# A change to a kernel

A Trainium2 kernel in Tile for eight cores. Each change is traced through the code before it is run; then its result is given, and at the end why.

## The inputs

From the reference program:

~~~python
D_MODEL = 2048
BATCH = 1
SEQ = 256
DEPTH = 2
CHUNK = 64
N_META = 16
Q_BLOCK = 128
N_MIXERS = 4
NORM_EPS = 1e-6
LN_EPS = 1e-5
SWA_HEADS = 32
SWA_KV_HEADS = 8
SWA_GROUP = SWA_HEADS // SWA_KV_HEADS
SWA_HEAD_DIM = D_MODEL // SWA_HEADS
SWA_WINDOW = 128
SWA_WINDOW_CHUNKS = SWA_WINDOW // CHUNK
DIFF_HEAD_DIM = 128
DIFF_HEADS = D_MODEL // (2 * DIFF_HEAD_DIM)
CONV_WIDTH = 31
MLA_HEADS = 16
MLA_Q_RANK = 512
MLA_KV_RANK = 512
MLA_NOPE_DIM = 128
MLA_ROPE_DIM = 64
MLA_V_DIM = 128
ROPE_THETA = 10000.0
D_FF = 4 * D_MODEL
N_SWA_LAYERS = (DEPTH + N_MIXERS - 1) // N_MIXERS
N_DIFF_LAYERS = (DEPTH + N_MIXERS - 2) // N_MIXERS
N_CONV_LAYERS = (DEPTH + N_MIXERS - 3) // N_MIXERS
N_MLA_LAYERS = (DEPTH + N_MIXERS - 4) // N_MIXERS
kernel_name = "hybrid_chunk_causal_interleaved_trunk"
~~~

The reference program's inputs, by name, type and shape, before any split over the cores:

~~~text
x: bfloat16 [1, 256, 2048]
meta_tokens: bfloat16 [16, 2048]
mix_pre_g: bfloat16 [2, 2048]
mix_post_g: bfloat16 [2, 2048]
ffn_pre_g: bfloat16 [2, 2048]
ffn_post_g: bfloat16 [2, 2048]
swa_w_in: bfloat16 [1, 2048, 3072]
swa_sinks: bfloat16 [1, 32]
swa_w_out: bfloat16 [1, 2048, 2048]
diff_w_in: bfloat16 [1, 2048, 6144]
diff_lam_q1: bfloat16 [1, 128]
diff_lam_k1: bfloat16 [1, 128]
diff_lam_q2: bfloat16 [1, 128]
diff_lam_k2: bfloat16 [1, 128]
diff_subln_g: bfloat16 [1, 256]
diff_w_out: bfloat16 [1, 2048, 2048]
conv_w_pw1: bfloat16 [0, 2048, 4096]
conv_b_pw1: bfloat16 [0, 4096]
conv_w_dw: bfloat16 [0, 31, 2048]
conv_b_dw: bfloat16 [0, 2048]
conv_ln_g: bfloat16 [0, 2048]
conv_ln_b: bfloat16 [0, 2048]
conv_w_pw2: bfloat16 [0, 2048, 2048]
conv_b_pw2: bfloat16 [0, 2048]
mla_w_in: bfloat16 [0, 2048, 1088]
mla_q_norm_g: bfloat16 [0, 512]
mla_kv_norm_g: bfloat16 [0, 512]
mla_w_uq: bfloat16 [0, 512, 3072]
mla_w_ukv: bfloat16 [0, 512, 4096]
mla_w_out: bfloat16 [0, 2048, 2048]
ffn_w1: bfloat16 [2, 2048, 8192]
ffn_w2: bfloat16 [2, 8192, 2048]
~~~

## The kernel

This version passes the check below. Parts that the changes do not touch are left out, as marked.

~~~python
import math
import concourse.bass as bass
import concourse.tile as tile
from concourse import mybir
from concourse.masks import make_identity
ALL = ("core_a", "core_b", "hbm")
BF = mybir.dt.bfloat16
F32 = mybir.dt.float32
HF = mybir.dt.float16
AF = mybir.ActivationFunctionType
ALU = mybir.AluOpType
AX = mybir.AxisListType
G8 = [list(range(8))]
D = 2048
KT = 16
NEG = -1e30
RMS_EPS = 1e-6
SUB_EPS = 1e-5
SC0 = 64 ** -0.5
SC1 = 128 ** -0.5
def input_shard_spec():
    return {
        "meta_tokens": (ALL, None),
        "swa_sinks": (None, ALL),
        "swa_w_out": (None, ALL, None),
        "diff_w_out": (None, ALL, None),
        "ffn_w1": (None, None, ALL),
        "ffn_w2": (None, ALL, None),
    }
def kernel(tc: tile.TileContext, ins: dict, outs: list) -> None:
# ... lines 31 to 33 left out
    PSUM = bass.MemoryType.PSUM
    pid_sp = nc.sync.partition_id()
    NT = [18, 16]
    TOK = [144, 128]
    GOFF = [0, 144]
    with (
        tc.tile_pool(name="const", bufs=1) as cp,
        tc.tile_pool(name="wts", bufs=1) as wp,
        tc.tile_pool(name="act", bufs=1) as ap,
        tc.tile_pool(name="tmp", bufs=2) as tp,
        tc.tile_pool(name="acc", bufs=4, space=PSUM) as accp,
        tc.tile_pool(name="ps", bufs=4, space=PSUM) as psp,
    ):
        def acc_tile():
            return accp.tile([128, 512], F32, name="acc", tag="acc")
        def ps_tile(dt=F32):
            return psp.tile([128, 512 if dt == F32 else 1024], dt, name="ps", tag="ps")
        chain = []
        def paced(dst, src, lim=3):
            d = nc.sync.dma_start(out=dst, in_=src)
            if len(chain) >= lim:
                tc.add_manual_dep(
                    d.ins,
                    chain[-lim].ins.name,
                    mybir.DependencyInfo(mybir.DependencyClass.Sync, mybir.DependencyReason.DATA),
                    reason="pace the weight loads",
                )
            chain.append(d)
            return d
        nc.scalar.preload_act_table_set("natural_log_exp_and_others")
        x = ins["x"]
        xt_ = ap.tile([128, 2304], BF, name="xt", tag="xh")
# ... lines 66 to 69 left out
        g1 = cp.tile([128, 128], BF, name="g1")
        for i, nm in enumerate(("mix_pre_g", "ffn_pre_g", "mix_post_g", "ffn_post_g")):
# ... lines 72 to 74 left out
        g2 = cp.tile([6, 128], BF, name="g2")
        nc.scalar.dma_start(out=g2[0:2, :], in_=ins["diff_subln_g"][:, :].rearrange("l (k p) -> (l k) p", p=128))
        for i, nm in enumerate(("diff_lam_q1", "diff_lam_k1", "diff_lam_q2", "diff_lam_k2")):
            nc.scalar.dma_start(out=g2[2 + i : 3 + i, :], in_=ins[nm][:, :])
        sink = cp.tile([128, 4], BF, name="sink")
        nc.scalar.dma_start(out=sink[:], in_=ins["swa_sinks"][0:1, :].to_broadcast([128, 4]))
        wqkv0 = wp.tile([128, KT, 448], BF, name="wqkv0")
# ... lines 82 to 87 left out
        def load_wout(l):
            t = wp.tile([128, 2, D], BF, name=f"wout{l}")
            src = ins[("swa_w_out", "diff_w_out")[l]][0].rearrange("(k p) n -> p k n", p=128)
            for c in range(4):
                paced(t[:, :, 512 * c : 512 * c + 512], src[:, :, 512 * c : 512 * c + 512])
            return t
        def load_w1(l):
            res = []
            src = ins["ffn_w1"][l].rearrange("(k p) n -> p k n", p=128)
            for c in range(4):
                t = wp.tile([128, KT, 256], BF, name=f"w1_{c}", tag=f"w1_{c}")
                for kq in range(4):
                    ks = slice(4 * kq, 4 * kq + 4)
                    paced(t[:, ks, :], src[:, ks, 256 * c : 256 * c + 256])
                res.append(t)
            return res
        def load_w2(l):
            res = []
            src = ins["ffn_w2"][l].rearrange("(k p) n -> p k n", p=128)
            for c in range(4):
                t = wp.tile([128, 8, 512], BF, name=f"w2_{c}", tag=f"w2_{c}")
                for kq in range(4):
                    ks = slice(2 * kq, 2 * kq + 2)
                    paced(t[:, ks, :], src[:, ks, 512 * c : 512 * c + 512])
                res.append(t)
            return res
        wout = [load_wout(0)]
        w1 = load_w1(0)
        w2 = load_w2(0)
        wd = []
        dsrc = ins["diff_w_in"][0].rearrange("(k p) n -> p k n", p=128)
        for c in range(3):
            wd.append(wp.tile([128, KT, 256], BF, name=f"wd{c}"))
# ... lines 121 to 125 left out
        identf = cp.tile([128, 128], F32, name="identf")
        make_identity(nc, identf[:])
        ident = cp.tile([128, 128], BF, name="ident")
        nc.vector.tensor_copy(ident[:], identf[:])
        identh = cp.tile([128, 128], HF, name="identh")
        nc.vector.tensor_copy(identh[:], identf[:])
        ones = cp.tile([128, 128], BF, name="ones")
        nc.vector.memset(ones[:], 1.0)
        onesf = cp.tile([128, 128], F32, name="onesf")
        nc.gpsimd.memset(onesf[:], 1.0)
        eps = cp.tile([128, 1], F32, name="eps")
        nc.vector.memset(eps[:], RMS_EPS)
        epss = cp.tile([128, 1], F32, name="epss")
        nc.vector.memset(epss[:], SUB_EPS)
        maskA = cp.tile([128, 144], BF, name="maskA")
        nc.gpsimd.memset(maskA[:], 0.0)
        nc.gpsimd.memset(maskA[0:64, :].rearrange("p (r t) -> p r t", t=18)[:, 4:8, 2:18], NEG)
        maskB = cp.tile([128, 208], BF, name="maskB")
# ... lines 144 to 146 left out
        maskB1 = cp.tile([128, 272], BF, name="maskB1")
# ... lines 148 to 151 left out
        gall = cp.tile([128, 8, KT], F32, name="gall")
        nc.vector.tensor_copy(gall[:].rearrange("p a k -> p (a k)"), gp[:, 0:128])
        MIX_PRE, FFN_PRE, MIX_POST, FFN_POST = 0, 2, 4, 6
        gp2 = ps_tile(BF)
        nc.tensor.transpose(gp2[:, 0:6], g2[:, :], ident[0:6, 0:6])
        gown = cp.tile([128, 6], F32, name="gown")
        nc.vector.tensor_copy(gown[:], gp2[:, 0:6])
        U = [ap.tile([128, 8, KT * NT[h]], HF, name=f"U{h}") for h in range(2)]
        FR = [[ap.tile([128, 8, 8 * NT[h]], BF, name=f"FR{h}_{p}") for p in range(2)] for h in range(2)]
        FP = [[ap.tile([128, 8, 8 * NT[h]], BF, name=f"FP{h}_{p}") for p in range(2)] for h in range(2)]
        H = [ap.tile([128, KT, NT[h]], F32, name=f"H{h}") for h in range(2)]
        RB = [ap.tile([128, 8, NT[h]], F32, name=f"RB{h}") for h in range(2)]
        kz = {}
        vt = {}
        kz["A"] = [ap.tile([128, 144], HF, name=f"kzA{i}") for i in range(2)]
        kz["B"] = [ap.tile([128, 208], HF, name=f"kzB{i}") for i in range(2)]
        vt["A"] = ap.tile([128, 144], HF, name="vtA")
        vt["B"] = ap.tile([128, 208], HF, name="vtB")
        VZ = {}
        for nm in ("A", "B"):
# ... lines 172 to 174 left out
            VZ[nm] = [ap.tile([128, 192], HF, name=f"VZ{nm}{i}") for i in range(2)]
# ... lines 176 to 184 left out
        def next_sem():
            s = cc.sems[sem_i[0]]
            sem_i[0] += 1
            return s
        def gather(dst, src):
            s = next_sem()
            inc = cc.remote_dma_broadcast_einops(dst, src, remote_sem=s, repeat="R p f -> S p R f")
            cc.wait_inc(s, inc, acquire=[dst])
        def scatter(dst, src):
            s = next_sem()
            inc = cc.remote_dma_broadcast_einops(dst, src, remote_sem=s, rearrange="R p S f -> S p R f")
            cc.wait_inc(s, inc, acquire=[dst])
        def bk(v, nt):
            return v.unsqueeze(2).to_broadcast([128, KT, nt])
        def bt(v, nt):
            return v.unsqueeze(1).to_broadcast([128, KT, nt])
        def ktv(t, nt):
            return t[:, 0 : KT * nt].rearrange("p (k t) -> p k t", t=nt)
        def col_ssq(parts, nt):
            sp = ps_tile()
            for i, v in enumerate(parts):
                k = v.shape[1]
                sq = tp.tile([128, KT, 18], F32, name="sq", tag="sq")
                sqv = sq[:].rearrange("p k t -> p (k t)")[:, 0 : k * nt].rearrange("p (k t) -> p k t", t=nt)
                nc.scalar.activation(sqv, v, AF.Square)
                ss = tp.tile([128, 18], F32, name="ss", tag="ss")
                nc.vector.tensor_reduce(ss[:, 0:nt], sqv.rearrange("p k t -> p t k"), AX.X, ALU.add)
                nc.tensor.matmul(sp[:, 0:nt], onesf[:], ss[:, 0:nt], start=(i == 0), stop=(i == len(parts) - 1))
            return sp[:, 0:nt]
        def pow_mean(sp, nt, power, name):
            ln = tp.tile([128, 18], F32, name="ln", tag="ln")
            nc.scalar.activation(ln[:, 0:nt], sp, AF.Ln, scale=1.0 / D, bias=eps[:])
            r = tp.tile([128, 18], F32, name=name, tag=name)
            nc.scalar.activation(r[:, 0:nt], ln[:, 0:nt], AF.Exp, scale=power)
            return r[:, 0:nt]
        def send_rb(h):
            nt = NT[h]
            rbs = tp.tile([128, 18], F32, name="rbs", tag="rbs")
            ln = tp.tile([128, 18], F32, name="ln", tag="ln")
            sp = col_ssq([H[h][:]], nt)
            nc.scalar.activation(ln[:, 0:nt], sp, AF.Ln, scale=1.0 / D, bias=eps[:])
            nc.scalar.activation(rbs[:, 0:nt], ln[:, 0:nt], AF.Exp, scale=-0.5)
            gather(RB[h][:], rbs[:, 0:nt])
        gpg = cp.tile([128, 3, KT], F32, name="gpg")
        for i, (a, b) in enumerate(((MIX_POST, FFN_PRE), (FFN_POST, MIX_PRE + 1), (MIX_POST + 1, FFN_PRE + 1))):
            nc.vector.tensor_tensor(gpg[:, i, :], gall[:, a, :], gall[:, b, :], ALU.mult)
        def own(h, nt, dt, gpost, gpre, gpgi, udt, r2=None):
            hv = H[h][:, :, NT[h] - nt : NT[h]]
            T = tp.tile([128, KT * 18], F32, name="T", tag=f"T{h}", bufs=1)
            Tv = ktv(T, nt)
            for p in range(2):
                fr = FR[h][p][:, :, 0 : 8 * nt]
                fr = fr if dt == BF else fr.bitcast(dt)
                t4 = tp.tile([128, 4, 144], F32, name="t4", tag="t4")
                v = t4[:, :, 0 : 8 * nt]
                nc.vector.tensor_tensor(v, fr[:, 0:4, :], fr[:, 4:8, :], ALU.add)
                nc.vector.tensor_tensor(v[:, 0:2, :], v[:, 0:2, :], v[:, 2:4, :], ALU.add)
                nc.vector.tensor_tensor(T[:, 8 * nt * p : 8 * nt * (p + 1)], v[:, 0, :], v[:, 1, :], ALU.add)
            sp = col_ssq([Tv[:, 0:8, :], Tv[:, 8:16, :]], nt)
            if gpgi is not None:
                gg = tp.tile([128, KT * 18], F32, name="gg", tag="gg")
                nc.vector.tensor_tensor(ktv(gg, nt), Tv, bk(gpg[:, gpgi, :], nt), ALU.mult)
                hg = tp.tile([128, KT * 18], F32, name="hg", tag="hg")
                nc.gpsimd.tensor_tensor(ktv(hg, nt), hv, bk(gall[:, gpre, :], nt), ALU.mult)
            if r2 is not None:
                s2 = tp.tile([128, 18], F32, name="s2", tag="s2")
                nc.vector.tensor_tensor(s2[:, 0:nt], sp, r2[1], ALU.mult)
                sp = s2[:, 0:nt]
            rp = pow_mean(sp, nt, -0.5, "rp")
            if r2 is not None:
                nc.vector.tensor_tensor(rp, rp, r2[0], ALU.mult)
            if gpgi is not None:
                us = tp.tile([128, KT * 18], udt, name="us", tag=f"us{h}", bufs=1)
                nc.vector.tensor_tensor(ktv(gg, nt), ktv(gg, nt), bt(rp, nt), ALU.mult)
                nc.vector.tensor_tensor(us[:, 0 : KT * nt], gg[:, 0 : KT * nt], hg[:, 0 : KT * nt], ALU.add)
                dst = U[h][:, :, 0 : KT * nt]
                gather(dst if udt == HF else dst.bitcast(udt), us[:, 0 : KT * nt])
            gt = tp.tile([128, KT * 18], F32, name="gt", tag="gt")
            nc.vector.tensor_tensor(ktv(gt, nt), Tv, bk(gall[:, gpost, :], nt), ALU.mult)
            nc.vector.tensor_tensor(ktv(gt, nt), ktv(gt, nt), bt(rp, nt), ALU.mult)
            return hv, gt
        def ffn_stats(h, nt, hv):
            sp = col_ssq([hv], nt)
            r2 = pow_mean(sp, nt, -1.0, f"r2_{h}")
            r4 = tp.tile([128, 18], F32, name="r4", tag=f"r4_{h}")
            nc.vector.tensor_tensor(r4[:, 0:nt], r2, r2, ALU.mult)
            return r2, r4[:, 0:nt]
        xp = ps_tile(BF)
        xpv = xp[:, 0 : KT * 34].rearrange("p (k t) -> p k t", t=34)
        for kt in range(KT):
            nc.tensor.transpose(xpv[:, kt, :], xt[:, 128 * kt : 128 * kt + 128], ident[0:34, 0:34])
        for h in range(2):
            nt = NT[h]
            src = xpv[:, :, 18 * h : 18 * h + nt]
            us = tp.tile([128, KT * 18], HF, name="us0", tag=f"us{h}", bufs=1)
            nc.vector.tensor_tensor(ktv(us, nt), src, bk(gall[:, MIX_PRE, :], nt), ALU.mult)
            gather(U[h][:, :, 0 : KT * nt], us[:, 0 : KT * nt])
            nc.scalar.copy(H[h][:], src)
        for h in range(2):
            send_rb(h)
        nc.gpsimd.tensor_copy(wqkv0[:, :, 384:448], wqkv0[:, :, 256:320])
        subg = cp.tile([128, 2], F32, name="subg")
        nc.vector.tensor_scalar_mul(subg[:], gown[:, 0:2], 1.0 - lambda_init)
        nsink = cp.tile([128, 4], F32, name="nsink")
        nc.vector.tensor_scalar_mul(nsink[:], sink[:], -1.0)
        psink = cp.tile([128, 4], F32, name="psink")
        nc.vector.tensor_copy(psink[:], sink[:])
        psinkm = cp.tile([128, 1], F32, name="psinkm")
        nsinkm = cp.tile([128, 1], F32, name="nsinkm")
# ... lines 294 to 296 left out
        lamv = cp.tile([128, 2], F32, name="lamv")
# ... lines 298 to 301 left out
        lame = cp.tile([128, 2], F32, name="lame")
        nc.scalar.activation(lame[:], lps[:, 0:2], AF.Exp)
        nlam = cp.tile([128, 1], F32, name="nlam")
        nc.vector.tensor_tensor(nlam[:], lame[:, 1:2], lame[:, 0:1], ALU.subtract)
        nc.vector.tensor_scalar_add(nlam[:], nlam[:], -lambda_init)
        def urhs(h, nt, kt, lo=0, dt=HF):
            v = U[h][:, :, 0 : KT * nt]
            if dt != HF:
                v = v.bitcast(dt)
            return v.rearrange("p r (k t) -> p r k t", t=nt)[:, :, kt, lo:nt]
        def mm16(acc, wt, c0, h, lo=0):
            a = acc.rearrange("p (r t) -> p r t", r=8)
            for kt in range(KT):
                nc.tensor.matmul(
                    a, wt[:, kt, c0 : c0 + 128], urhs(h, NT[h], kt, lo), start=(kt == 0), stop=(kt == KT - 1)
                )
        qs0 = [ap.tile([128, 2, TOK[h]], HF, name=f"qs0_{h}") for h in range(2)]
        osb = [ap.tile([128, 2, TOK[h]], HF, name=f"osb{h}") for h in range(2)]
        def r8(v):
            return v.rearrange("p (r t) -> p r t", r=8)
        def qkv0(h):
            n = TOK[h]
            nm = "AB"[h]
            ko = 0 if h == 0 else 80
            rb = RB[h]
            rbf = rb[:].rearrange("p r t -> p (r t)")
            a = acc_tile()
            mm16(a[:, 0:n], wqkv0, 256, h)
            nc.vector.tensor_tensor(kz[nm][0][0:64, ko : ko + n], a[0:64, 0:n], rbf[0:64, :], ALU.mult)
            nc.vector.tensor_tensor(vt[nm][64:128, ko : ko + n], a[64:128, 0:n], rbf[64:128, :], ALU.mult)
            a = acc_tile()
            mm16(a[:, 0:n], wqkv0, 320, h)
            nc.vector.tensor_tensor(kz[nm][1][64:128, ko : ko + n], a[64:128, 0:n], rbf[64:128, :], ALU.mult)
            for j in range(2):
                a = acc_tile()
                mm16(a[:, 0:n], wqkv0, 128 * j, h)
                if h == 0:
                    av = r8(a[:, 0:n])
                    nc.vector.tensor_tensor(r8(qs0[0][:, j, 16:144]), av[:, :, 2:18], rb[:, :, 2:18], ALU.mult)
                    nc.vector.tensor_tensor(r8(qs0[0][:, j, 0:16]), av[:, :, 0:2], rb[:, :, 0:2], ALU.mult)
                else:
                    nc.vector.tensor_tensor(qs0[1][:, j, :], a[:, 0:n], rbf, ALU.mult)
            if h == 0:
                for (dst, src, rows) in (
                    (kz["B"][0], kz["A"][0], slice(0, 64)),
                    (kz["B"][1], kz["A"][1], slice(64, 128)),
                    (vt["B"], vt["A"], slice(64, 128)),
                ):
                    sv = r8(src[rows, :])
                    nc.gpsimd.tensor_copy(r8(dst[rows, 0:16]), sv[:, :, 0:2])
                    nc.gpsimd.tensor_copy(
                        dst[rows, 16:80].rearrange("p (r t) -> p r t", r=4), sv[:, 4:8, 2:18]
                    )
        def vtrans0(nm, i, lo, kn):
            vp = ps_tile(HF)
            nc.tensor.transpose(vp[0:kn, 0:128], vt[nm][:, lo : lo + kn], identh[:])
            nc.vector.tensor_copy(VZ[nm][i][0:kn, 64:128], vp[0:kn, 64:128])
        def attn0(h):
            nm = "AB"[h]
            nk = 144 if h == 0 else 208
            k0 = 128 if h == 0 else 80
            k1 = nk - k0
            qc = slice(16, 144) if h == 0 else slice(0, 128)
            mask = maskA if h == 0 else maskB
            if h == 0:
                vtrans0(nm, 0, 0, k0)
            vtrans0(nm, 1, k0, k1)
            if h == 0:
                vtrans0("B", 0, 0, 80)
            rm = tp.tile([128, 4], F32, name="rm", tag="rm")
# ... lines 372 to 380 left out
            nm_t = tp.tile([128, 4], F32, name="nm", tag="nm")
            nc.vector.scalar_tensor_tensor(nm_t[:], rm[:], -SC0, nsink[:], ALU.mult, ALU.min)
            es = tp.tile([128, 4], F32, name="es", tag="es")
            nc.vector.tensor_tensor(es[:], nm_t[:], psink[:], ALU.add)
            nc.scalar.activation(es[:], es[:], AF.Exp)
            P = tp.tile([128, 4, 208], HF, name="P", tag="P")
            den = tp.tile([128, 4], F32, name="den", tag="den")
# ... lines 388 to 397 left out
            nc.vector.reciprocal(den[:], den[:])
            for hd in range(4):
                nc.vector.tensor_scalar_mul(P[:, hd, 0:nk], P[:, hd, 0:nk], den[:, hd : hd + 1])
            PT = []
            for lo, kn in ((0, k0), (k0, k1)):
                ptp = ps_tile(HF)
                for hd in range(4):
                    nc.tensor.transpose(ptp[0:kn, 128 * hd : 128 * hd + 128], P[:, hd, lo : lo + kn], identh[:])
                pt = tp.tile([128, 512], HF, name="PT", tag=f"PT{lo > 0}")
                nc.vector.tensor_copy(pt[0:kn, :], ptp[0:kn, 0:512])
                PT.append((pt, kn))
            op = ps_tile()
            for p in range(2):
                o = op[:, 128 * p : 128 * p + 128]
                idx = 0
                for ti, (pt, kn) in enumerate(PT):
                    for hh in range(2):
                        hd = 2 * p + hh
                        nc.tensor.matmul(
                            o,
                            VZ[nm][ti][0:kn, 64 - 64 * hh : 192 - 64 * hh],
                            pt[0:kn, 128 * hd : 128 * hd + 128],
                            start=(idx == 0),
                            stop=(idx == 3),
                        )
                        idx += 1
            if h == 1:
                nc.vector.tensor_copy(osb[1][:].rearrange("p j t -> p (j t)"), op[:, 0:256])
            else:
                for j in range(2):
                    nc.vector.tensor_copy(r8(osb[0][:, j, :])[:, :, 2:18], r8(op[:, 128 * j : 128 * j + 128]))
            if h == 0:
                mp = ps_tile()
                for hd in range(4):
                    nc.tensor.matmul(
                        mp[32 * hd : 32 * hd + 32, 0:16],
                        qs0[0][:, hd // 2, 0:32],
# ... lines 435 to 439 left out
                rmm = tp.tile([128, 1], F32, name="rmm", tag="rmm")
                nc.vector.tensor_reduce(rmm[:], mp[:, 0:16], AX.X, ALU.max)
                nc.vector.scalar_tensor_tensor(rmm[:], rmm[:], -SC0, nsinkm[:], ALU.mult, ALU.min)
                esm = tp.tile([128, 1], F32, name="esm", tag="esm")
                nc.vector.tensor_tensor(esm[:], rmm[:], psinkm[:], ALU.add)
                nc.scalar.activation(esm[:], esm[:], AF.Exp)
                Pm = tp.tile([128, 16], HF, name="Pm", tag="Pm")
                dm = tp.tile([128, 1], F32, name="dm", tag="dm")
                nc.scalar.activation(Pm[:], mp[:, 0:16], AF.Exp, bias=rmm[:], scale=SC0, accum_out=dm[:])
                nc.vector.tensor_tensor(dm[:], dm[:], esm[:], ALU.add)
                nc.vector.reciprocal(dm[:], dm[:])
                nc.vector.tensor_scalar_mul(Pm[:], Pm[:], dm[:])
                pmp = ps_tile(HF)
                nc.tensor.transpose(pmp[0:16, 0:128], Pm[:], identh[:])
                PmT = tp.tile([16, 128], HF, name="PmT", tag="PmT")
                nc.vector.tensor_copy(PmT[:], pmp[0:16, 0:128])
                om = ps_tile()
                for p in range(2):
                    for hh in range(2):
                        hd = 2 * p + hh
                        nc.tensor.matmul(
                            om[:, 16 * p : 16 * p + 16],
                            VZ["B"][0][0:16, 64 - 64 * hh : 192 - 64 * hh],
# ... lines 463 to 466 left out
                for j in range(2):
                    nc.vector.tensor_copy(r8(osb[0][:, j, :])[:, :, 0:2], r8(om[:, 16 * j : 16 * j + 16]))
        def pair_evac(a, n, nt, dst, m2, eng):
            for q in range(2):
                m = 2 * m2 + q
                o = dst[:, :, m * nt : (m + 1) * nt]
                v = r8(a[:, q * n : (q + 1) * n])
                if eng == 0:
                    nc.scalar.copy(o, v)
                else:
                    nc.vector.tensor_copy(o, v)
        def out_proj(l, h, nt):
            n = 8 * nt
            for p in range(2):
                dst = FP[h][p][:, :, 0 : 8 * nt].bitcast(HF)
                for m2 in range(4):
                    a = acc_tile()
                    for q in range(2):
                        m = 8 * p + 2 * m2 + q
                        for kt in range(2):
                            nc.tensor.matmul(
                                a[:, q * n : (q + 1) * n],
                                wout[l][:, kt, 128 * m : 128 * m + 128],
                                osb[h][:, kt, 0:n],
                                start=(kt == 0),
                                stop=(kt == 1),
                            )
                    pair_evac(a, n, nt, dst, m2, m2 % 2)
                scatter(FR[h][p][:, :, 0 : 8 * nt].bitcast(HF), dst)
        hid_ = ap.tile([128, 2304], BF, name="hid", tag="xh")
        hid = [hid_[:, 1152 * h : 1152 * (h + 1)].rearrange("p (i t) -> p i t", i=8) for h in range(2)]
        def ffn1(h, nt):
            n = 8 * nt
            for i2 in range(4):
                a = acc_tile()
                for q in range(2):
                    av = r8(a[:, q * n : (q + 1) * n])
                    for kt in range(KT):
                        nc.tensor.matmul(
                            av,
                            w1[i2][:, kt, 128 * q : 128 * q + 128],
                            urhs(h, nt, kt, dt=BF),
                            start=(kt == 0),
                            stop=(kt == KT - 1),
                        )
                rl = tp.tile([128, 288], F32, name="rl", tag="rl")
                nc.scalar.activation(rl[:, 0 : 2 * n], a[:, 0 : 2 * n], AF.Relu)
                rv = rl[:, 0 : 2 * n].rearrange("p (q t) -> p q t", q=2)
                nc.vector.tensor_tensor(hid[h][:, 2 * i2 : 2 * i2 + 2, 0:n], rv, rv, ALU.mult)
        def ffn2(h, nt, p):
            n = 8 * nt
            dst = FP[h][p][:, :, 0 : 8 * nt]
            for m2 in range(4):
                a = acc_tile()
                for q in range(2):
                    m = 8 * p + 2 * m2 + q
                    for i in range(8):
                        nc.tensor.matmul(
                            a[:, q * n : (q + 1) * n],
                            w2[m // 4][:, i, 128 * (m % 4) : 128 * (m % 4) + 128],
                            hid[h][:, i, 0:n],
                            start=(i == 0),
                            stop=(i == 7),
                        )
                pair_evac(a, n, nt, dst, m2, m2 % 2)
            scatter(FR[h][p][:, :, 0 : 8 * nt], dst)
        def after_mixer(l, h, nt):
            hv, gt = own(h, nt, HF, MIX_POST + l, FFN_PRE + l, 2 * l, BF)
            nc.vector.tensor_tensor(hv, hv, ktv(gt, nt), ALU.add)
            return ffn_stats(h, nt, hv)
        def after_ffn0(h, r2):
            nt = NT[h]
            hv, gt = own(h, nt, BF, FFN_POST, MIX_PRE + 1, 1, HF, r2)
            nc.vector.tensor_tensor(hv, hv, ktv(gt, nt), ALU.add)
            send_rb(h)
        K1 = ap.tile([128, 2, 272], HF, name="K1")
        V1 = [ap.tile([128, 256], HF, name=f"V1_{i}") for i in range(3)]
        qs1 = [ap.tile([128, 2, 128], HF, name=f"qs1_{h}") for h in range(2)]
        def qkv1(h):
            n = TOK[h]
            go = GOFF[h]
            rb = RB[h]
            rbf = rb[:].rearrange("p r t -> p (r t)")
            lo = NT[h] - 16
            for j in range(2):
                a = acc_tile()
                mm16(a[:, 0:n], wd[1], 128 * j, h)
                nc.vector.tensor_tensor(K1[:, j, go : go + n], a[:, 0:n], rbf, ALU.mult)
            for j in range(2):
                a = acc_tile()
                mm16(a[:, 0:128], wd[0], 128 * j, h, lo)
                nc.vector.tensor_tensor(r8(qs1[h][:, j, :]), r8(a[:, 0:128]), rb[:, :, lo:], ALU.mult)
            vT = tp.tile([128, 2, 144], HF, name="vT", tag="vT")
            for j in range(2):
                a = acc_tile()
                mm16(a[:, 0:n], wd[2], 128 * j, h)
                nc.vector.tensor_tensor(vT[:, j, 0:n], a[:, 0:n], rbf, ALU.mult)
            vp = ps_tile(HF)
            for j in range(2):
                nc.tensor.transpose(vp[:, 128 * j : 128 * j + 128], vT[:, j, 0:128], identh[:])
            nc.vector.tensor_copy(V1[0 if h == 0 else 2][:], vp[:, 0:256])
            if h == 0:
                vp = ps_tile(HF)
                for j in range(2):
                    nc.tensor.transpose(vp[0:16, 128 * j : 128 * j + 128], vT[:, j, 128:144], identh[:])
                nc.vector.tensor_copy(V1[1][0:16, :], vp[0:16, 0:256])
        def attn1(h):
            nk = 144 if h == 0 else 272
            mask = maskA if h == 0 else maskB1
            rm = tp.tile([128, 2], F32, name="rm1", tag="rm1")
            sps = []
            for i in range(2):
                sp = ps_tile()
                nc.tensor.matmul(sp[:, 0:nk], qs1[h][:, i, :], K1[:, i, 0:nk], start=True, stop=False)
                nc.tensor.matmul(sp[:, 0:nk], ident[:], mask[:, 0:nk], start=False, stop=True)
                nc.vector.tensor_reduce(rm[:, i : i + 1], sp[:, 0:nk], AX.X, ALU.max)
                sps.append(sp)
            nmt = tp.tile([128, 2], F32, name="nm1", tag="nm1")
            nc.vector.tensor_scalar_mul(nmt[:], rm[:], -SC1)
            P = tp.tile([128, 2, 272], F32, name="P1", tag="P")
            den = tp.tile([128, 2], F32, name="den1", tag="den1")
            for i in range(2):
                nc.scalar.activation(
                    P[:, i, 0:nk], sps[i][:, 0:nk], AF.Exp, bias=nmt[:, i : i + 1], scale=SC1, accum_out=den[:, i : i + 1]
                )
            nc.vector.reciprocal(den[:], den[:])
            nc.vector.tensor_tensor(den[:, 1:2], den[:, 1:2], nlam[:], ALU.mult)
            nc.vector.tensor_scalar_mul(P[:, 1, 0:nk], P[:, 1, 0:nk], den[:, 1:2])
            dif = tp.tile([128, 272], HF, name="dif", tag="dif")
            nc.vector.scalar_tensor_tensor(
                dif[:, 0:nk], P[:, 0, 0:nk], den[:, 0:1], P[:, 1, 0:nk], ALU.mult, ALU.add
            )
            ptp = ps_tile(HF)
            DT = tp.tile([128, 3, 128], HF, name="DT", tag="DT")
            tiles = [(0, 0, 128), (1, 128, 16)] + ([(2, 144, 128)] if h == 1 else [])
            for ti, lo, kn in tiles:
                nc.tensor.transpose(ptp[0:kn, 128 * ti : 128 * ti + 128], dif[:, lo : lo + kn], identh[:])
                nc.vector.tensor_copy(DT[0:kn, ti, :], ptp[0:kn, 128 * ti : 128 * ti + 128])
            op = ps_tile()
            opv = op[:, 0:256].rearrange("p (j t) -> p j t", j=2)
            for j in range(2):
                for x_, (ti, lo, kn) in enumerate(tiles):
                    nc.tensor.matmul(
                        opv[:, j, :],
                        V1[ti][0:kn, 128 * j : 128 * j + 128],
                        DT[0:kn, ti, :],
                        start=(x_ == 0),
                        stop=(x_ == len(tiles) - 1),
                    )
            sq = tp.tile([128, 2, 144], BF, name="sqa", tag="sqa")
            nc.scalar.activation(sq[:, :, 0:128], opv, AF.Square)
            sp = ps_tile()
            for j in range(2):
                nc.tensor.matmul(sp[:, 0:128], ones[:], sq[:, j, 0:128], start=(j == 0), stop=(j == 1))
            ln = tp.tile([128, 144], F32, name="lna", tag="lna")
            nc.scalar.activation(ln[:, 0:128], sp[:, 0:128], AF.Ln, scale=1.0 / 256, bias=epss[:])
            ro = tp.tile([128, 144], F32, name="ro", tag="ro")
            nc.scalar.activation(ro[:, 0:128], ln[:, 0:128], AF.Exp, scale=-0.5)
            for j in range(2):
                nc.vector.scalar_tensor_tensor(
                    osb[h][:, j, 0:128], opv[:, j, :], subg[:, j : j + 1], ro[:, 0:128], ALU.mult, ALU.mult
                )
        def final(h, r2):
            hv, gt = own(h, 16, BF, FFN_POST + 1, None, None, None, r2)
            ob = tp.tile([128, KT * 16], BF, name="ob", tag="ob")
            gv = ktv(gt, 16).rearrange("p (k e) t -> p e k t", e=2)
            hq = hv.rearrange("p (k e) t -> p e k t", e=2)
            obv = ob[:].rearrange("p (e k t) -> p e k t", e=2, t=16)
            for e in range(2):
                nc.vector.tensor_tensor(obv[:, e], hq[:, e], gv[:, e], ALU.add)
            tpz = ps_tile(BF)
            for e in range(2):
                nc.tensor.transpose(
                    tpz[:, 128 * e : 128 * e + 128],
                    ob[:, 128 * e : 128 * e + 128],
                    ident[:],
                )
            os_ = tp.tile([128, 256], BF, name="os_", tag="os_")
            nc.vector.tensor_copy(os_[:], tpz[:, 0:256])
            dst = U[h][:, :, 0:256].bitcast(BF)
            gather(dst, os_[:])
            ov = out[0, 128 * h : 128 * h + 128, :].rearrange("(r t) (k f) -> k t r f", t=16, f=256)
            for k in range(8):
                eng = nc.sync if k % 2 == 0 else nc.scalar
                eng.dma_start(out=ov[k], in_=dst[16 * k : 16 * k + 16, :, :])
        qkv0(0)
        attn0(0)
        qkv0(1)
        out_proj(0, 0, 18)
        attn0(1)
        r2 = [None, None]
        out_proj(0, 1, 16)
        r2[0] = after_mixer(0, 0, 18)
        ffn1(0, 18)
        ffn2(0, 18, 0)
        ffn2(0, 18, 1)
        r2[1] = after_mixer(0, 1, 16)
        ffn1(1, 16)
        w1 = load_w1(1)
        after_ffn0(0, r2[0])
        ffn2(1, 16, 0)
        ffn2(1, 16, 1)
        w2 = load_w2(1)
        qkv1(0)
        attn1(0)
        after_ffn0(1, r2[1])
        qkv1(1)
        out_proj(1, 0, 16)
        attn1(1)
        out_proj(1, 1, 16)
        r2[0] = after_mixer(1, 0, 16)
        ffn1(0, 16)
        ffn2(0, 16, 0)
        ffn2(0, 16, 1)
        r2[1] = after_mixer(1, 1, 16)
        ffn1(1, 16)
        final(0, r2[0])
        ffn2(1, 16, 0)
        ffn2(1, 16, 1)
        final(1, r2[1])
        cc_ctx.__exit__(None, None, None)
~~~

## The check

Each version is built for the chip and then run in the instruction-level simulator with its race detector on. The run must end, and the outputs must be finite and agree with the reference within bounds. A version can fail by a data race, a semaphore race, a deadlock, NaN or inf, wrong values, a read of memory that it has not written, or a refusal by the build. The simulator fills memory that was never written with NaN and refuses most reads of bytes that still belong to an earlier tile. Tile gives a tile its slot at its first write; tiles of one tag take their slots in the order in which the code first writes them, while other ready work may be reordered; a deadlock over slots is found when the kernel is built.

## Change 1, to the kernel above

~~~diff
--- before.py
+++ after.py
@@ -200,8 +200,8 @@
             return v.unsqueeze(1).to_broadcast([128, KT, nt])
         def ktv(t, nt):
             return t[:, 0 : KT * nt].rearrange("p (k t) -> p k t", t=nt)
-        def col_ssq(parts, nt):
-            sp = ps_tile()
+        def col_ssq(parts, nt, lat):
+            sums = []
             for i, v in enumerate(parts):
                 k = v.shape[1]
                 sq = tp.tile([128, KT, 18], F32, name="sq", tag="sq")
@@ -209,6 +209,10 @@
                 nc.scalar.activation(sqv, v, AF.Square)
                 ss = tp.tile([128, 18], F32, name="ss", tag="ss")
                 nc.vector.tensor_reduce(ss[:, 0:nt], sqv.rearrange("p k t -> p t k"), AX.X, ALU.add)
+                sums.append(ss)
+            yield lat, 120 * len(parts)
+            sp = ps_tile()
+            for i, ss in enumerate(sums):
                 nc.tensor.matmul(sp[:, 0:nt], onesf[:], ss[:, 0:nt], start=(i == 0), stop=(i == len(parts) - 1))
             return sp[:, 0:nt]
         def pow_mean(sp, nt, power, name):
@@ -217,11 +221,11 @@
             r = tp.tile([128, 18], F32, name=name, tag=name)
             nc.scalar.activation(r[:, 0:nt], ln[:, 0:nt], AF.Exp, scale=power)
             return r[:, 0:nt]
-        def send_rb(h):
+        def send_rb(h, lat=1600):
             nt = NT[h]
             rbs = tp.tile([128, 18], F32, name="rbs", tag="rbs")
             ln = tp.tile([128, 18], F32, name="ln", tag="ln")
-            sp = col_ssq([H[h][:]], nt)
+            sp = yield from col_ssq([H[h][:]], nt, lat)
             nc.scalar.activation(ln[:, 0:nt], sp, AF.Ln, scale=1.0 / D, bias=eps[:])
             nc.scalar.activation(rbs[:, 0:nt], ln[:, 0:nt], AF.Exp, scale=-0.5)
             gather(RB[h][:], rbs[:, 0:nt])
@@ -240,12 +244,15 @@
                 nc.vector.tensor_tensor(v, fr[:, 0:4, :], fr[:, 4:8, :], ALU.add)
                 nc.vector.tensor_tensor(v[:, 0:2, :], v[:, 0:2, :], v[:, 2:4, :], ALU.add)
                 nc.vector.tensor_tensor(T[:, 8 * nt * p : 8 * nt * (p + 1)], v[:, 0, :], v[:, 1, :], ALU.add)
-            sp = col_ssq([Tv[:, 0:8, :], Tv[:, 8:16, :]], nt)
             if gpgi is not None:
                 gg = tp.tile([128, KT * 18], F32, name="gg", tag="gg")
-                nc.vector.tensor_tensor(ktv(gg, nt), Tv, bk(gpg[:, gpgi, :], nt), ALU.mult)
                 hg = tp.tile([128, KT * 18], F32, name="hg", tag="hg")
                 nc.gpsimd.tensor_tensor(ktv(hg, nt), hv, bk(gall[:, gpre, :], nt), ALU.mult)
+                nc.gpsimd.tensor_tensor(ktv(gg, nt), Tv, bk(gpg[:, gpgi, :], nt), ALU.mult)
+            gt = tp.tile([128, KT * 18], F32, name="gt", tag="gt")
+            sp = yield from col_ssq([Tv[:, 0:8, :], Tv[:, 8:16, :]], nt, 4300)
+            if r2 is not None:
+                r2 = r2h[h]
             if r2 is not None:
                 s2 = tp.tile([128, 18], F32, name="s2", tag="s2")
                 nc.vector.tensor_tensor(s2[:, 0:nt], sp, r2[1], ALU.mult)
@@ -259,16 +266,16 @@
                 nc.vector.tensor_tensor(us[:, 0 : KT * nt], gg[:, 0 : KT * nt], hg[:, 0 : KT * nt], ALU.add)
                 dst = U[h][:, :, 0 : KT * nt]
                 gather(dst if udt == HF else dst.bitcast(udt), us[:, 0 : KT * nt])
-            gt = tp.tile([128, KT * 18], F32, name="gt", tag="gt")
             nc.vector.tensor_tensor(ktv(gt, nt), Tv, bk(gall[:, gpost, :], nt), ALU.mult)
             nc.vector.tensor_tensor(ktv(gt, nt), ktv(gt, nt), bt(rp, nt), ALU.mult)
             return hv, gt
+        r2h = [None, None]
         def ffn_stats(h, nt, hv):
-            sp = col_ssq([hv], nt)
+            sp = yield from col_ssq([hv], nt, 3500)
             r2 = pow_mean(sp, nt, -1.0, f"r2_{h}")
             r4 = tp.tile([128, 18], F32, name="r4", tag=f"r4_{h}")
             nc.vector.tensor_tensor(r4[:, 0:nt], r2, r2, ALU.mult)
-            return r2, r4[:, 0:nt]
+            r2h[h] = (r2, r4[:, 0:nt])
         xp = ps_tile(BF)
         xpv = xp[:, 0 : KT * 34].rearrange("p (k t) -> p k t", t=34)
         for kt in range(KT):
@@ -281,7 +288,8 @@
             gather(U[h][:, :, 0 : KT * nt], us[:, 0 : KT * nt])
             nc.scalar.copy(H[h][:], src)
         for h in range(2):
-            send_rb(h)
+            for _ in send_rb(h):
+                pass
         nc.gpsimd.tensor_copy(wqkv0[:, :, 384:448], wqkv0[:, :, 256:320])
         subg = cp.tile([128, 2], F32, name="subg")
         nc.vector.tensor_scalar_mul(subg[:], gown[:, 0:2], 1.0 - lambda_init)
@@ -311,6 +319,7 @@
             return v.rearrange("p r (k t) -> p r k t", t=nt)[:, :, kt, lo:nt]
         def mm16(acc, wt, c0, h, lo=0):
             a = acc.rearrange("p (r t) -> p r t", r=8)
+            yield 0, 16 * 8 * (NT[h] - lo) * 0.53
             for kt in range(KT):
                 nc.tensor.matmul(
                     a, wt[:, kt, c0 : c0 + 128], urhs(h, NT[h], kt, lo), start=(kt == 0), stop=(kt == KT - 1)
@@ -326,15 +335,15 @@
             rb = RB[h]
             rbf = rb[:].rearrange("p r t -> p (r t)")
             a = acc_tile()
-            mm16(a[:, 0:n], wqkv0, 256, h)
+            yield from mm16(a[:, 0:n], wqkv0, 256, h)
             nc.vector.tensor_tensor(kz[nm][0][0:64, ko : ko + n], a[0:64, 0:n], rbf[0:64, :], ALU.mult)
             nc.vector.tensor_tensor(vt[nm][64:128, ko : ko + n], a[64:128, 0:n], rbf[64:128, :], ALU.mult)
             a = acc_tile()
-            mm16(a[:, 0:n], wqkv0, 320, h)
+            yield from mm16(a[:, 0:n], wqkv0, 320, h)
             nc.vector.tensor_tensor(kz[nm][1][64:128, ko : ko + n], a[64:128, 0:n], rbf[64:128, :], ALU.mult)
             for j in range(2):
                 a = acc_tile()
-                mm16(a[:, 0:n], wqkv0, 128 * j, h)
+                yield from mm16(a[:, 0:n], wqkv0, 128 * j, h)
                 if h == 0:
                     av = r8(a[:, 0:n])
                     nc.vector.tensor_tensor(r8(qs0[0][:, j, 16:144]), av[:, :, 2:18], rb[:, :, 2:18], ALU.mult)
@@ -363,6 +372,7 @@
             k1 = nk - k0
             qc = slice(16, 144) if h == 0 else slice(0, 128)
             mask = maskA if h == 0 else maskB
+            yield 500, 1200
             if h == 0:
                 vtrans0(nm, 0, 0, k0)
             vtrans0(nm, 1, k0, k1)
@@ -398,34 +408,6 @@
             nc.vector.reciprocal(den[:], den[:])
             for hd in range(4):
                 nc.vector.tensor_scalar_mul(P[:, hd, 0:nk], P[:, hd, 0:nk], den[:, hd : hd + 1])
-            PT = []
-            for lo, kn in ((0, k0), (k0, k1)):
-                ptp = ps_tile(HF)
-                for hd in range(4):
-                    nc.tensor.transpose(ptp[0:kn, 128 * hd : 128 * hd + 128], P[:, hd, lo : lo + kn], identh[:])
-                pt = tp.tile([128, 512], HF, name="PT", tag=f"PT{lo > 0}")
-                nc.vector.tensor_copy(pt[0:kn, :], ptp[0:kn, 0:512])
-                PT.append((pt, kn))
-            op = ps_tile()
-            for p in range(2):
-                o = op[:, 128 * p : 128 * p + 128]
-                idx = 0
-                for ti, (pt, kn) in enumerate(PT):
-                    for hh in range(2):
-                        hd = 2 * p + hh
-                        nc.tensor.matmul(
-                            o,
-                            VZ[nm][ti][0:kn, 64 - 64 * hh : 192 - 64 * hh],
-                            pt[0:kn, 128 * hd : 128 * hd + 128],
-                            start=(idx == 0),
-                            stop=(idx == 3),
-                        )
-                        idx += 1
-            if h == 1:
-                nc.vector.tensor_copy(osb[1][:].rearrange("p j t -> p (j t)"), op[:, 0:256])
-            else:
-                for j in range(2):
-                    nc.vector.tensor_copy(r8(osb[0][:, j, :])[:, :, 2:18], r8(op[:, 128 * j : 128 * j + 128]))
             if h == 0:
                 mp = ps_tile()
                 for hd in range(4):
@@ -449,10 +431,41 @@
                 nc.vector.tensor_tensor(dm[:], dm[:], esm[:], ALU.add)
                 nc.vector.reciprocal(dm[:], dm[:])
                 nc.vector.tensor_scalar_mul(Pm[:], Pm[:], dm[:])
+            yield 3600, 600
+            PT = []
+            for lo, kn in ((0, k0), (k0, k1)):
+                ptp = ps_tile(HF)
+                for hd in range(4):
+                    nc.tensor.transpose(ptp[0:kn, 128 * hd : 128 * hd + 128], P[:, hd, lo : lo + kn], identh[:])
+                pt = tp.tile([128, 512], HF, name="PT", tag=f"PT{lo > 0}")
+                nc.vector.tensor_copy(pt[0:kn, :], ptp[0:kn, 0:512])
+                PT.append((pt, kn))
+            if h == 0:
                 pmp = ps_tile(HF)
                 nc.tensor.transpose(pmp[0:16, 0:128], Pm[:], identh[:])
                 PmT = tp.tile([16, 128], HF, name="PmT", tag="PmT")
                 nc.vector.tensor_copy(PmT[:], pmp[0:16, 0:128])
+            yield 700, 700
+            op = ps_tile()
+            for p in range(2):
+                o = op[:, 128 * p : 128 * p + 128]
+                idx = 0
+                for ti, (pt, kn) in enumerate(PT):
+                    for hh in range(2):
+                        hd = 2 * p + hh
+                        nc.tensor.matmul(
+                            o,
+                            VZ[nm][ti][0:kn, 64 - 64 * hh : 192 - 64 * hh],
+                            pt[0:kn, 128 * hd : 128 * hd + 128],
+                            start=(idx == 0),
+                            stop=(idx == 3),
+                        )
+                        idx += 1
+            if h == 1:
+                nc.vector.tensor_copy(osb[1][:].rearrange("p j t -> p (j t)"), op[:, 0:256])
+            else:
+                for j in range(2):
+                    nc.vector.tensor_copy(r8(osb[0][:, j, :])[:, :, 2:18], r8(op[:, 128 * j : 128 * j + 128]))
                 om = ps_tile()
                 for p in range(2):
                     for hh in range(2):
@@ -480,6 +493,7 @@
             for p in range(2):
                 dst = FP[h][p][:, :, 0 : 8 * nt].bitcast(HF)
                 for m2 in range(4):
+                    yield (500 if m2 + p == 0 else 0), 4 * n * 0.53
                     a = acc_tile()
                     for q in range(2):
                         m = 8 * p + 2 * m2 + q
@@ -500,6 +514,7 @@
             for i2 in range(4):
                 a = acc_tile()
                 for q in range(2):
+                    yield (4300 if i2 + q == 0 else 0), 16 * n * 0.53
                     av = r8(a[:, q * n : (q + 1) * n])
                     for kt in range(KT):
                         nc.tensor.matmul(
@@ -517,6 +532,7 @@
             n = 8 * nt
             dst = FP[h][p][:, :, 0 : 8 * nt]
             for m2 in range(4):
+                yield (500 if m2 + p == 0 else 0), 16 * n * 0.53
                 a = acc_tile()
                 for q in range(2):
                     m = 8 * p + 2 * m2 + q
@@ -531,14 +547,15 @@
                 pair_evac(a, n, nt, dst, m2, m2 % 2)
             scatter(FR[h][p][:, :, 0 : 8 * nt], dst)
         def after_mixer(l, h, nt):
-            hv, gt = own(h, nt, HF, MIX_POST + l, FFN_PRE + l, 2 * l, BF)
+            hv, gt = yield from own(h, nt, HF, MIX_POST + l, FFN_PRE + l, 2 * l, BF)
             nc.vector.tensor_tensor(hv, hv, ktv(gt, nt), ALU.add)
-            return ffn_stats(h, nt, hv)
-        def after_ffn0(h, r2):
+            spawn(ffn_stats(h, nt, hv))
+        def after_ffn0(h):
             nt = NT[h]
-            hv, gt = own(h, nt, BF, FFN_POST, MIX_PRE + 1, 1, HF, r2)
+            hv, gt = yield from own(h, nt, BF, FFN_POST, MIX_PRE + 1, 1, HF, True)
             nc.vector.tensor_tensor(hv, hv, ktv(gt, nt), ALU.add)
-            send_rb(h)
+            spawn(send_rb(h, 1600))
+            yield 4300, 0
         K1 = ap.tile([128, 2, 272], HF, name="K1")
         V1 = [ap.tile([128, 256], HF, name=f"V1_{i}") for i in range(3)]
         qs1 = [ap.tile([128, 2, 128], HF, name=f"qs1_{h}") for h in range(2)]
@@ -550,17 +567,18 @@
             lo = NT[h] - 16
             for j in range(2):
                 a = acc_tile()
-                mm16(a[:, 0:n], wd[1], 128 * j, h)
+                yield from mm16(a[:, 0:n], wd[1], 128 * j, h)
                 nc.vector.tensor_tensor(K1[:, j, go : go + n], a[:, 0:n], rbf, ALU.mult)
             for j in range(2):
                 a = acc_tile()
-                mm16(a[:, 0:128], wd[0], 128 * j, h, lo)
+                yield from mm16(a[:, 0:128], wd[0], 128 * j, h, lo)
                 nc.vector.tensor_tensor(r8(qs1[h][:, j, :]), r8(a[:, 0:128]), rb[:, :, lo:], ALU.mult)
             vT = tp.tile([128, 2, 144], HF, name="vT", tag="vT")
             for j in range(2):
                 a = acc_tile()
-                mm16(a[:, 0:n], wd[2], 128 * j, h)
+                yield from mm16(a[:, 0:n], wd[2], 128 * j, h)
                 nc.vector.tensor_tensor(vT[:, j, 0:n], a[:, 0:n], rbf, ALU.mult)
+            yield 500, 300
             vp = ps_tile(HF)
             for j in range(2):
                 nc.tensor.transpose(vp[:, 128 * j : 128 * j + 128], vT[:, j, 0:128], identh[:])
@@ -575,6 +593,7 @@
             mask = maskA if h == 0 else maskB1
             rm = tp.tile([128, 2], F32, name="rm1", tag="rm1")
             sps = []
+            yield 0, 500
             for i in range(2):
                 sp = ps_tile()
                 nc.tensor.matmul(sp[:, 0:nk], qs1[h][:, i, :], K1[:, i, 0:nk], start=True, stop=False)
@@ -596,12 +615,14 @@
             nc.vector.scalar_tensor_tensor(
                 dif[:, 0:nk], P[:, 0, 0:nk], den[:, 0:1], P[:, 1, 0:nk], ALU.mult, ALU.add
             )
+            yield 2900, 200
             ptp = ps_tile(HF)
             DT = tp.tile([128, 3, 128], HF, name="DT", tag="DT")
             tiles = [(0, 0, 128), (1, 128, 16)] + ([(2, 144, 128)] if h == 1 else [])
             for ti, lo, kn in tiles:
                 nc.tensor.transpose(ptp[0:kn, 128 * ti : 128 * ti + 128], dif[:, lo : lo + kn], identh[:])
                 nc.vector.tensor_copy(DT[0:kn, ti, :], ptp[0:kn, 128 * ti : 128 * ti + 128])
+            yield 500, 300
             op = ps_tile()
             opv = op[:, 0:256].rearrange("p (j t) -> p j t", j=2)
             for j in range(2):
@@ -615,6 +636,7 @@
                     )
             sq = tp.tile([128, 2, 144], BF, name="sqa", tag="sqa")
             nc.scalar.activation(sq[:, :, 0:128], opv, AF.Square)
+            yield 500, 100
             sp = ps_tile()
             for j in range(2):
                 nc.tensor.matmul(sp[:, 0:128], ones[:], sq[:, j, 0:128], start=(j == 0), stop=(j == 1))
@@ -626,14 +648,15 @@
                 nc.vector.scalar_tensor_tensor(
                     osb[h][:, j, 0:128], opv[:, j, :], subg[:, j : j + 1], ro[:, 0:128], ALU.mult, ALU.mult
                 )
-        def final(h, r2):
-            hv, gt = own(h, 16, BF, FFN_POST + 1, None, None, None, r2)
+        def final(h):
+            hv, gt = yield from own(h, 16, BF, FFN_POST + 1, None, None, None, True)
             ob = tp.tile([128, KT * 16], BF, name="ob", tag="ob")
             gv = ktv(gt, 16).rearrange("p (k e) t -> p e k t", e=2)
             hq = hv.rearrange("p (k e) t -> p e k t", e=2)
             obv = ob[:].rearrange("p (e k t) -> p e k t", e=2, t=16)
             for e in range(2):
                 nc.vector.tensor_tensor(obv[:, e], hq[:, e], gv[:, e], ALU.add)
+            yield 1500, 200
             tpz = ps_tile(BF)
             for e in range(2):
                 nc.tensor.transpose(
@@ -649,39 +672,49 @@
             for k in range(8):
                 eng = nc.sync if k % 2 == 0 else nc.scalar
                 eng.dma_start(out=ov[k], in_=dst[16 * k : 16 * k + 16, :, :])
-        qkv0(0)
-        attn0(0)
-        qkv0(1)
-        out_proj(0, 0, 18)
-        attn0(1)
-        r2 = [None, None]
-        out_proj(0, 1, 16)
-        r2[0] = after_mixer(0, 0, 18)
-        ffn1(0, 18)
-        ffn2(0, 18, 0)
-        ffn2(0, 18, 1)
-        r2[1] = after_mixer(0, 1, 16)
-        ffn1(1, 16)
-        w1 = load_w1(1)
-        after_ffn0(0, r2[0])
-        ffn2(1, 16, 0)
-        ffn2(1, 16, 1)
-        w2 = load_w2(1)
-        qkv1(0)
-        attn1(0)
-        after_ffn0(1, r2[1])
-        qkv1(1)
-        out_proj(1, 0, 16)
-        attn1(1)
-        out_proj(1, 1, 16)
-        r2[0] = after_mixer(1, 0, 16)
-        ffn1(0, 16)
-        ffn2(0, 16, 0)
-        ffn2(0, 16, 1)
-        r2[1] = after_mixer(1, 1, 16)
-        ffn1(1, 16)
-        final(0, r2[0])
-        ffn2(1, 16, 0)
-        ffn2(1, 16, 1)
-        final(1, r2[1])
+        jobs = []
+        clock = [0.0]
+        def add_job(gen, prio):
+            lat, cost = next(gen)
+            jobs.append([clock[0] + lat, prio, len(jobs), cost, gen])
+        def spawn(gen):
+            add_job(gen, -1)
+        def half(h):
+            nonlocal w1, w2
+            yield from qkv0(h)
+            yield from attn0(h)
+            yield from out_proj(0, h, NT[h])
+            yield from after_mixer(0, h, NT[h])
+            yield from ffn1(h, NT[h])
+            if h == 1:
+                w1 = load_w1(1)
+            yield from ffn2(h, NT[h], 0)
+            yield from ffn2(h, NT[h], 1)
+            if h == 1:
+                w2 = load_w2(1)
+            yield from after_ffn0(h)
+            yield from qkv1(h)
+            yield from attn1(h)
+            yield from out_proj(1, h, 16)
+            yield from after_mixer(1, h, 16)
+            yield from ffn1(h, 16)
+            yield from ffn2(h, 16, 0)
+            yield from ffn2(h, 16, 1)
+            yield from final(h)
+        with tc.manual_schedule(engines={mybir.EngineType.PE}):
+            add_job(half(0), 0)
+            add_job(half(1), 1)
+            while jobs:
+                ready = [j for j in jobs if j[0] <= clock[0]]
+                if ready:
+                    job = min(ready, key=lambda j: (j[3] > 800, j[1], j[2]))
+                else:
+                    job = min(jobs, key=lambda j: j[0])
+                clock[0] = max(clock[0], job[0]) + job[3]
+                try:
+                    lat, cost = next(job[4])
+                    job[0] = clock[0] + lat
+                    job[3] = cost
+                except StopIteration:
+                    jobs.remove(job)
         cc_ctx.__exit__(None, None, None)
~~~

### Trace

1. Hunks in diff order.
 - `col_ssq` becomes a generator: all `ss` tiles (tag "ss", bufs 2) are written first, then `yield lat, 120 * len(parts)`, then `ps_tile()` and the matmuls.
 - `send_rb`, `own` and `ffn_stats` delegate to it with latencies 1600, 4300 and 3500. `own` moves the `gg` product to gpsimd, allocates `gt` earlier and reads `r2h[h]` after the yield.
 - The first `send_rb` calls are drained in a plain loop.
 - `mm16`, `qkv0`, `attn0`, `out_proj`, `ffn1`, `ffn2`, `qkv1`, `attn1` and `final` gain yields. In `attn0` the P transposes and `op` move behind the meta-token scores.
 - `after_mixer` and `after_ffn0` spawn the statistics jobs.
 - The straight call list becomes two `half(h)` generators, a simulated clock, and `tc.manual_schedule(engines={mybir.EngineType.PE})`.

2. New operands. `nc.gpsimd.tensor_tensor(ktv(gg, nt), Tv, bk(gpg...), ALU.mult)` reads T and gpg, both SBUF from `tp` and `cp`, and writes SBUF. The Trainium skill's PSUM page bars GpSimd only from PSUM, so the operand is legal. Its later reader on Vector is a tracked access.

3. Question: can `r2h[h]` still be None when `own` reads it? `after_mixer` spawns `ffn_stats` with latency 3500. The same half then runs eight `ffn1` and eight `ffn2` pieces before `own`, and a spawned job has cost 120 and priority -1. It is served long before, and `r2h[h] = (r2, r4[:, 0:nt])` closes the point.

4. Question: can half 0 use layer-0 `w1` in layer 1, since half 1 does the reload? This needs the clock. A piece runs at `max(clock, ready) + cost`, and the code after its yield is then emitted. Piece costs: mm16 is 1221 (h 0) or 1085 (16 columns per rank); ffn pieces are 1221 or 1085 (16 columns); out_proj pieces are 305 or 271.
 - Half 0 `qkv0`: 1221, 2442, 3663, 4884. Half 1 runs one piece to 5969. Half 0 `attn0` scores to 7169, next ready 10769. Half 1 pieces to 8254, 9339, 10424.
 - Half 0 11369; half 1 scores 12569; half 0 13269; eight out_proj pieces from 13769 to 16211. `own(0)` then writes two ss, ready 20511.
 - Half 1 16811, then 18211; out_proj from 18711. After seven pieces, 20611; half 0 resumes to 20851 and spawns stats(0), ready 24351. Half 1's eighth piece ends at 21122 and `own(1)` writes two ss, ready 25422.

5. Slots of "ss" so far: stats(0) holds one, and `own(1)` writes a second and needs a third. The stats(0) matmul is emitted at 24471, before `own(1)`'s at 26612. The third write therefore waits on a release whose matmul is earlier on PE, and no cycle forms here.

6. Clock continued.
 - Half 0 `ffn1` piece 1 ends 26372; half 1's matmuls at 26612, with stats(1) spawned, ready 30112. Half 0 reaches 30275, stats(1) runs to 30395, half 0 finishes `ffn1` at 35279.
 - Half 1's first `ffn1` piece ends 36364. Half 0's eight `ffn2` pieces end 46132; its `own` is ready at 50432.
 - Half 1 pieces 2 to 5 end 50472. Half 0 resumes to 50712 and spawns send_rb(0), ready 52312; half 0 next at 55012. Half 1 pieces 6 and 7 end 52882, send_rb(0) 53002, piece 8 54087. Here `w1 = load_w1(1)` runs.
 Half 0 is still before `qkv1`, so its layer-1 `ffn1` sees the new list. The question of step 4 closes for w1.

7. Layer 1.
 - Half 1 `ffn2` piece 1: ready 54587, ends 55672. Half 0 `qkv1`: two at 1221, two at 1085, two at 1221, ending 62726; next ready 63226.
 - Half 1 piece 2 ends 63811. Half 0 64111, then scores to 64611, next ready 67511. Half 1 pieces 3, 4, 5 end 65696, 66781, 67866.
 - Half 0 68066, ready 68566. Half 1 piece 6 69151. Half 0 69451, ready 69951. Half 1 piece 7 70536. Half 0 70636, and out_proj(1,0) is ready at 71136.
 - Half 1 piece 8 ends 71721. `w2 = load_w2(1)` follows, well before half 0's layer-1 `ffn2`.

8. Right after 71721, half 1 enters `after_ffn0(1)`: `own` writes ss j and k, and yields 4300, ready 76021. Half 0 runs its eight out_proj pieces from 71721 to about 73892, then `after_mixer(1,0)`: `own` writes ss l and m, ready 73892 + 4300 = 78192.
 With two slots, l follows j and m follows k.
 At 76021 half 1 is the earliest job. Its j and k matmuls are emitted at 76261, so l and m can get their slots after them.

9. Question: what does half 1 do next? It finishes `own` and calls `spawn(send_rb(h, 1600))`. `add_job` runs `next(gen)` at once, so `col_ssq` writes a fifth ss, n, while l and m are both unread. n follows l in its slot, or at best needs either l or m released.
 The spawned job is ready at 76261 + 1600 = 77861. Half 0 is ready at 78192, and half 1 itself at 80561. No job is ready at 76261, so `min(jobs, key=lambda j: j[0])` takes send_rb(1). Its matmul of n is emitted at 77981, ahead of the matmuls of l and m, emitted after 78192.

10. Can reordering dissolve this? The PE matmul of n needs the reduce that writes n. That reduce needs the slot of l or m. Releasing it needs the matmul `onesf[:], ss` of l or m. `tc.manual_schedule(engines={mybir.EngineType.PE})` covers PE, and the clock loop exists to choose its order, so those matmuls stand behind that of n. Ready work on Vector or Scalar cannot move them.
 In the earlier code each `col_ssq` emitted its matmul directly after each reduce, so no such inversion existed.

11. Is the margin sound? From 71721: send_rb(1) is ready after 4300 + 240 + 1600 = 6140; half 0 after 8 × 271.36 + 4300 = 6471. The difference is 331. Rounding in the earlier sums is a few units, and out_proj(1,0) was ready 585 before 71721, so the alignment holds.

12. Other places, briefly. `acc_tile()` before a yield claims no slot, since the first write is the later matmul. `gt` is likewise first written after the yield. Tag "P" has two slots, and each half has at most one live P. The unprinted parts of `attn0` do not touch "ss".

13. Weighing. The slot cycle on "ss" between send_rb(1) and `own(0)` of layer 1 follows from the fixed clock, so it is met on every schedule that keeps PE order. Forecast: the build finds a deadlock over slots. The remaining doubt is whether the manual PE order is strictly the emitted one.

Verdict before the run: it deadlocks (chance of passing: 9 in 100).

### Result

The version deadlocked.

~~~text
concourse.bass_interp.DeadlockException: Deadlock detected!
Tile ss_1866 (needed by I-1867, InstTensorReduce from kernel.py::211) is waiting for a slot of tag 'ss' (without tag= or offset=, a tile's tag is its name) of pool 'tmp' (bufs=2); all of that tag's slots are held by ss_1838, ss_1842.
If the tiles on a line above must be live at the same time, raise bufs= for their tag or give some of them another tag.
Core 0, ins I-1869, InstMatmult from kernel.py::216 deadlocked waiting for instruction I-1867, InstTensorReduce from kernel.py::211 to complete in instruction I-1869
Core 0, ins I-1870, InstActivation from kernel.py::229 deadlocked waiting for instruction I-1869, InstMatmult from kernel.py::216 to complete in instruction I-1870
Core 0, ins I-1871, InstActivation from kernel.py::230 deadlocked waiting for instruction I-1870, InstActivation from kernel.py::229 to complete in instruction I-1871
Core 0, ins I-1872, InstRemoteDMABroadcastHostgenTriggerAnt from kernel.py::191 deadlocked waiting for instruction I-1871, InstActivation from kernel.py::230 to complete in instruction I-1872
Core 0, ins I-1873, InstRemoteWaitInc from kernel.py::192 deadlocked waiting for instruction I-1872, InstRemoteDMABroadcastHostgenTriggerAnt from kernel.py::191 to complete in instruction I-1873
Core 0, ins I-1875, InstMatmult from kernel.py::216 deadlocked waiting for instruction I-1869, InstMatmult from kernel.py::216 to start in instruction I-1875
Core 0, ins I-1876, InstMatmult from kernel.py::216 deadlocked waiting for instruction I-1869, InstMatmult from kernel.py::216 to start in instruction I-1876
Core 0, ins I-1878, InstActivation from kernel.py::220 deadlocked waiting for instruction I-1876, InstMatmult from kernel.py::216 to complete in instruction I-1878
Core 0, ins I-1878, InstActivation from kernels/til
~~~

## Trying a fix

Step 9 found it. ss_1866, written by the reduce I-1867, is its n; ss_1838 and ss_1842 are l and m. I-1869, the matmul of send_rb(1), needs I-1867, and I-1875 and I-1876, the matmuls that free l and m, stand behind I-1869 on PE.

~~~diff
--- before.py
+++ after.py
@@ -208,5 +208,5 @@
                 sqv = sq[:].rearrange("p k t -> p (k t)")[:, 0 : k * nt].rearrange("p (k t) -> p k t", t=nt)
                 nc.scalar.activation(sqv, v, AF.Square)
-                ss = tp.tile([128, 18], F32, name="ss", tag="ss")
+                ss = tp.tile([128, 18], F32, name="ss", tag="ss", bufs=4)
                 nc.vector.tensor_reduce(ss[:, 0:nt], sqv.rearrange("p k t -> p t k"), AX.X, ALU.add)
                 sums.append(ss)
~~~

Each half holds at most two unread ss tiles from own, or one from a spawned job, which is served before that half's next own; four slots cover both halves. Other tmp tiles that cross a yield, such as gg, hg, P, dif and DT, number one per half and have two slots. Two more ss slots take 144 bytes per partition before padding, in an SBUF already rather full. A race in unprinted lines is the remaining risk. Chance of passing: 84 in 100.

The patched version passed the check.

The run confirms that four `ss` slots remove the deadlock and let the version pass; it was not run on a chip. The patch cures the fault. It gives up no overlap and no part of the change, only 144 bytes per partition before padding. The forecast's "have two slots" is false for `T`, which also crosses the yield: its tag is `f"T{h}", bufs=1`, one slot per half. The printed lines show no other place to mend.

## Why change 1 failed

The rule comes from the code: once `col_ssq` yields between the reduces and their matmuls, the `ss` tiles that all suspended jobs hold share one tag, and a fixed PE order keeps a later matmul from freeing a slot early. Before the change each reduce was followed at once by the matmul that frees its tile, so the pool's `bufs=2` was enough.

On a chip. The build stops while the instructions are being ordered, so no program exists and nothing reaches a chip.

The trace in hindsight. The forecast was right, and by the true cause. Steps 8 to 10 decided it, and they hold: the spawned job writes a further `ss` while the other half's `own` has two unread, and the earlier ready time, 77861 against 78192, puts its matmul first on PE.

Step 12's claim that the unprinted parts of `attn0` "do not touch" the tag rested on left-out lines. Step 13's doubt about strict PE order is settled by the waits for a matmul "to start". The patched version keeps that order, changes only the slot count of `ss` and passes.

To carry over. When a yield separates a tile's write from the matmul that frees it, and jobs interleave under a fixed PE order, replay the order and compare the live tiles of each shared tag with its `bufs`. A tile beyond that count may only wait, as in step 5; it deadlocks when the matmuls that would free its slots stand on PE behind one that needs the waiting tile. Count the writes that a spawned job makes before its first yield.
